# A change to a kernel

A Trainium2 kernel in Tile for eight cores. Each change is traced through the code before it is run; then its result is given, and at the end why.

## The inputs

From the reference program:

~~~python
D_MODEL = 1024
BATCH = 1
SEQ = 128
DEPTH = 1
DEC_BATCH = 1
DEC_SEQ = 1024
PAST_LEN = 128
GRID_W = 64
POOL_GROUPS = 4
POOL_GROUP_DIM = D_MODEL // 8
POOL_DIM = POOL_GROUPS * POOL_GROUP_DIM
POOL_WINDOWS = (2, 4, 8, 16)
DN_HEADS = 8
DN_HEAD_DIM = D_MODEL // DN_HEADS
DN_DIM = DN_HEADS * DN_HEAD_DIM
CONV_K = 5
CHUNK = 64
N_BRANCH = 2
N_EXPERTS = 16
EXPERT_DIM = D_MODEL
EC_FACTOR = 2
EPS = 1e-6
OFF_POOL = 0
OFF_Q = OFF_POOL + POOL_DIM
OFF_K = OFF_Q + DN_DIM
OFF_V = OFF_K + DN_DIM
OFF_G = OFF_V + DN_DIM
OFF_BETA = OFF_G + DN_DIM
OFF_ALPHA = OFF_BETA + 2 * DN_HEADS
OFF_MERGE = OFF_ALPHA + 2 * DN_HEADS
IN_COLS = OFF_MERGE + N_BRANCH * D_MODEL
kernel_name = "hybrid_pool_deltanet_ec_diffusion_step"
~~~

The reference program's inputs, by name, type and shape, before any split over the cores:

~~~text
x_prompt: bfloat16 [1, 128, 1024]
x_sample: bfloat16 [1, 1024, 1024]
state_dn_fwd: bfloat16 [1, 1, 8, 128, 128]
state_dn_bwd: bfloat16 [1, 1, 8, 128, 128]
c: bfloat16 [1, 1024]
c_ctx: bfloat16 [1024]
ada_w: bfloat16 [1, 1024, 6144]
ada_b: bfloat16 [1, 6144]
norm1_g: bfloat16 [1, 1024]
norm2_g: bfloat16 [1, 1024]
w_in: bfloat16 [1, 1024, 6688]
pool_w: bfloat16 [1, 4, 128, 128]
pool_scale: bfloat16 [1, 512]
pool_proj: bfloat16 [1, 512, 1024]
dn_conv: bfloat16 [1, 5, 3072]
dn_a_log: bfloat16 [1, 2, 8]
dn_dt_bias: bfloat16 [1, 2, 8]
dn_onorm_g: bfloat16 [1, 128]
dn_proj: bfloat16 [1, 1024, 1024]
w_out: bfloat16 [1, 1024, 1024]
router_w: bfloat16 [1, 1024, 16]
exp_w_gate: bfloat16 [1, 16, 1024, 1024]
exp_w_up: bfloat16 [1, 16, 1024, 1024]
exp_w_down: bfloat16 [1, 16, 1024, 1024]
final_norm_g: bfloat16 [1024]
~~~

## The kernel

This version passes the check below. Parts that the changes do not touch are left out, as marked.

~~~python
import numpy as np
from concourse import mybir, bass
F32 = mybir.dt.float32
F16 = mybir.dt.float16
BF = mybir.dt.bfloat16
ACT = mybir.ActivationFunctionType
OP = mybir.AluOpType
AX = mybir.AxisListType
ALL = [list(range(8))]
EIGHT = ("core_a", "core_b", "hbm")
DBG = False
WIN = (2, 4, 8, 16)
def input_shard_spec():
    return {
        "exp_w_gate": (None, EIGHT, None, None),
        "exp_w_up": (None, EIGHT, None, None),
        "exp_w_down": (None, EIGHT, None, None),
    }
def _win(L, w):
    t = np.arange(L)
    lo = np.clip(t - w // 2, 0, L)
    hi = np.clip(t + w // 2, 0, L)
    m = np.zeros((L, L), np.float64)
    for i in range(L):
        m[i, lo[i]:hi[i]] = 1.0 / (hi[i] - lo[i])
    return m
def _consts():
    P = 128
# ... lines 29 to 42 left out
    c16["iota"] = np.tile(r[None, :], (P, 1)).astype(float)
# ... lines 44 to 51 left out
    def cat(c, dt):
        off, o = {}, 0
        for n in c:
            off[n] = o
            o += c[n].shape[1]
        return np.concatenate([c[n] for n in c], 1).astype(dt), off
# ... lines 58 to 66 left out
def kernel(tc, ins, outs):
    nc = tc.nc
    V, S, G, PE = nc.vector, nc.scalar, nc.gpsimd, nc.tensor
# ... lines 70 to 74 left out
    def dbg(name, ap):
        if not DBG:
            return
        t = nc.dram_tensor("dbg_" + name, list(ap.shape), ap.dtype)
        nc.sync.dma_start(out=t[:], in_=ap)
    pid = nc.partition_id()
    def coll(shared, sends):
        with tc.collective(replica_groups=ALL, shared_outs=[o for o, _, _ in sends], sems=1) as cc:
            (recv,) = cc.sems
            n = 0
            for o, i, kw in sends:
                n += cc.remote_dma_broadcast_einops(o, i, remote_sem=recv, **kw)
            cc.wait_inc(recv, n, acquire=[o for o, _, _ in sends])
    def coll_rs(out, in_, pat):
        with tc.collective(replica_groups=ALL, shared_outs=[out], shared_ins=[in_], sems=1) as cc:
            (recv,) = cc.sems
            n = cc.remote_dma_broadcast_einops(out, in_, remote_sem=recv, reduce=pat, op=OP.add)
            cc.wait_inc(recv, n, acquire=[out], acquire_for_writing=[in_])
    import contextlib
    with contextlib.ExitStack() as es:
        pers = es.enter_context(tc.tile_pool(name="pers", bufs=1))
        es.enter_context(tc.manual_schedule())
        psum = es.enter_context(tc.tile_pool(name="psum", bufs=8, space=bass.MemoryType.PSUM))
        def ps(cols=512, dt=F32, p=128):
            return psum.tile([p, cols], dt, name="ps", tag="ps")
        def T(pool, shape, dt, name, tag=None):
            return pool.tile(list(shape), dt, name=name, tag=tag or name)
        flip = [0]
        def evac(out, in_):
            flip[0] ^= 1
            if flip[0]:
                V.tensor_copy(out, in_)
            else:
                S.activation(out, in_, ACT.Copy)
        def r3(ap, n, f=128):
            return ap[:, 0:n * f].rearrange("p (j f) -> p j f", f=f)
        C16 = T(pers, a16.shape, F16, "C16")
        C32 = T(pers, a32.shape, F32, "C32")
        def c16(n):
            return C16[:, off16[n]:off16[n] + 128]
        def c32(n):
            return C32[:, off32[n]:off32[n] + 128]
        id16, id32, ones32, iota, ones16 = c16("ident"), c32("ident"), c32("ones"), c16("iota"), c16("ones")
        iotap = C32[:, off32["iotap"]:off32["iotap"] + 1]
        def cstart(sends):
            cm = tc.collective(replica_groups=ALL, shared_outs=[o for o, _, _ in sends], sems=1)
            cc = cm.__enter__()
            (recv,) = cc.sems
            n = 0
            for o, i, kw in sends:
                n += cc.remote_dma_broadcast_einops(o, i, remote_sem=recv, **kw)
            return cm, cc, recv, n, [o for o, _, _ in sends]
        def cwait(h):
            cm, cc, recv, n, o = h
            cc.wait_inc(recv, n, acquire=o)
            cm.__exit__(None, None, None)
        def cmulti(outs_, n):
            cm = tc.collective(replica_groups=ALL, shared_outs=outs_, sems=n)
            return cm, cm.__enter__()
        def csend(hm, i, sends):
            hm_cm, cc = hm
            return i, sum(cc.remote_dma_broadcast_einops(o, a_, remote_sem=cc.sems[i], **kw) for o, a_, kw in sends), [o for o, _, _ in sends]
        def cget(hm, w):
            i, n, o = w
            hm[1].wait_inc(hm[1].sems[i], n, acquire=o)
        def after(loads, h):
            for ld in loads:
                tc.add_manual_dep(ld.ins, h[1].last_trigger.ins.name, mybir.DependencyInfo(mybir.DependencyClass.Sync, mybir.DependencyReason.DATA), reason="send first")
        neghalf = T(pers, [128, 160], F32, "neghalf")
        V.memset(neghalf[:], -0.5)
        def rsqrt(out, in_, p=128):
            n = in_.shape[-1]
            G.tensor_tensor(out=out, in0=in_, in1=neghalf[0:p, 0:n], op=OP.pow)
# ... lines 148 to 153 left out
        recvP = T(pers, [64, 8, 144], F16, "recvP")
# ... lines 155 to 160 left out
        LB = T(pers, [128, 2, 16], F32, "LB")
        gF = T(pers, [128, 1024], BF, "gF")
        stS = T(pers, [128, 2, 128], BF, "stS")
        wp = es.enter_context(tc.tile_pool(name="wp", bufs=1))
        Wmh_ = T(wp, [128, 9, 1024], BF, "Wmh", tag="s2")
        Wdn_ = T(wp, [128, 9, 1024], BF, "Wdn", tag="s3")
        Wmh, Wdn = Wmh_[:, 0:8, :], Wdn_[:, 0:8, :]
        win = ins["w_in"][0].rearrange("(k p) f -> p k f", p=128)
        es2 = es.enter_context(contextlib.ExitStack())
        with tc.tile_pool(name="sh", bufs=1, side="right") as sh, contextlib.ExitStack() as fs:
            fl = contextlib.ExitStack()
            lp = fl.enter_context(tc.tile_pool(name="lp", bufs=1, side="left"))
            fa = contextlib.ExitStack()
            fr = fa.enter_context(tc.tile_pool(name="front", bufs=1, side="left"))
            xst = fa.enter_context(tc.tile_pool(name="xst", bufs=2, side="left"))
# ... lines 176 to 179 left out
            def rowload(q, r, lo, n, ap):
                q.dma_start(out=r[lo:lo + n, :], in_=ap.rearrange("(a b) -> a b", b=128))
            def xtile(t):
                xt = xst.tile([128, 1024], BF, name="xt", tag="xt", bufs=9)
                dma(out=xt[:], in_=ins["x_sample"][0, 128 * t:128 * t + 128, :] if t < 8 else ins["x_prompt"][0])
                return xt
            def halfload(dst, src):
                return [dma(out=dst[:, 0:8, 512 * q:512 * q + 512], in_=src[:, :, 512 * q:512 * q + 512]) for q in range(2)]
            W = {}
            def wload(pool, nm, e, tag=None, slots=8, h=None, cols_=None):
                if cols_:
                    w = T(pool, [128, cols_], BF, nm + str(e), tag)
                    W[nm, e] = w[:, 0:8192].rearrange("p (k f) -> p k f", k=8)
                else:
                    w = T(pool, [128, slots, 1024], BF, nm + str(e), tag)
                    W[nm, e] = w[:, 0:8, :]
                ld = halfload(W[nm, e], ins["exp_w_" + nm][0, e].rearrange("(k p) f -> p k f", p=128))
                if h is not None:
                    after(ld, h)
# ... lines 199 to 245 left out
            def lateload():
                Wpp = T(wp, [128, 4, 1024], BF, "Wpp", tag="s4")
                Wml = T(wp, [128, 8320], BF, "Wml", tag="s1")[:, 0:8192].rearrange("p (k f) -> p k f", k=8)
                halfload(Wml, win[:, :, 4640:5664])
                dma(out=Wpp[:], in_=ins["pool_proj"][0].rearrange("(k p) f -> p k f", p=128))
                return Wpp, Wml
            def warm(n):
                p = ps()
                for _ in range(n):
                    PE.matmul(p[:, 0:128], lhsT=id16, rhs=id16, start=True, stop=True)
# ... lines 256 to 267 left out
            def ada(w, nm, c0, g0):
                pm = ps()
                for m in range(nm):
                    for k in range(8):
                        PE.matmul(pm[:, 2 * m:2 * m + 2], lhsT=w[:, k, 128 * m:128 * m + 128], rhs=cnd[:, k, :], start=(k == 0), stop=(k == 7))
                mine = T(sh, [128, 2 * nm], F32, "mine%d" % g0)
                V.tensor_tensor(out=mine[:].rearrange("p (m a) -> p m a", a=2), in0=pm[:, 0:2 * nm].rearrange("p (m a) -> p m a", a=2),
                                in1=cols[:, c0:c0 + nm].unsqueeze(2).to_broadcast([128, nm, 2]), op=OP.add)
                return [(mod[:, g0:g0 + 8 * nm, :].rearrange("p (r m) a -> p r (m a)", r=8), mine[:], dict(repeat="R p f -> S p R f"))]
# ... lines 277 to 283 left out
            def sq(t):
                if t in (1, 5, 7):
                    jk = xst.tile([128, 1024], F16, name="jky", tag="jky", bufs=1)
                    V.scalar_tensor_tensor(out=jk[:], in0=xts[t][:], scalar=1.0, in1=xts[t][:], op0=OP.mult, op1=OP.mult, accum_out=ssx[:, t:t + 1])
                else:
                    jk = xst.tile([128, 1024], F16, name="jkx", tag="jkx", bufs=1)
                    S.activation(jk[:], xts[t][:], ACT.Square, accum_out=ssx[:, t:t + 1])
            def rs(lo, n):
                V.tensor_scalar(out=ssx[:, lo:lo + n], in0=ssx[:, lo:lo + n], scalar1=1.0 / 1024, scalar2=1e-6, op0=OP.mult, op1=OP.add)
                rsqrt(rx[:, lo:lo + n], ssx[:, lo:lo + n])
            def xn(t):
                xns[t] = xst.tile([128, 1024], F16, name="xn", tag="xn", bufs=5)
                V.tensor_scalar(out=xns[t][:], in0=xts[t][:], scalar1=rx[:, t:t + 1], scalar2=None, op0=OP.mult)
            def tp4(t0):
                bs = [ps(1024, F16) for _ in range(4)]
                for t in range(4):
                    for k in range(8):
                        o = 512 * (k % 2) + 128 * t
                        PE.transpose(bs[k // 2][:, o:o + 128], xns[t0 + t][:, 128 * k:128 * k + 128], id16)
                tps[t0] = bs
            def mod4(t0):
                for k in range(8):
                    o, i = h1[:, k, 128 * t0:128 * t0 + 512], tps[t0][k // 2][:, 512 * (k % 2):512 * (k % 2) + 512]
                    if k in (0, 1, 4, 5):
                        V.tensor_scalar(out=o, in0=i, scalar1=A1[:, k, 0:1], scalar2=mod[:, k, 0:1], op0=OP.mult, op1=OP.add)
                    else:
                        S.activation(o, i, ACT.Identity, scale=A1[:, k, 0:1], bias=mod[:, k, 0:1])
            def tp8():
                tps[8] = [ps(1024, F16), ps(1024, F16)]
                for k in range(8):
                    PE.transpose(tps[8][k % 2][:, 128 * k:128 * k + 128], xns[8][:, 128 * k:128 * k + 128], id16)
            def mod8():
                for k in range(8):
                    o, i = h1[:, k, 1024:1152], tps[8][k % 2][:, 128 * k:128 * k + 128]
                    if k % 2:
                        S.activation(o, i, ACT.Identity, scale=A1[:, k, 1:2], bias=mod[:, k, 1:2])
                    else:
                        V.tensor_scalar(out=o, in0=i, scalar1=A1[:, k, 1:2], scalar2=mod[:, k, 1:2], op0=OP.mult, op1=OP.add)
            pqs, pgs = {}, {}
            def projq(m, lo, n):
                p = pqs[m, lo] = ps()
                for k in range(8):
                    PE.matmul(p[:, 0:n], lhsT=Wq[:, k, m, :], rhs=h1[:, k, lo:lo + n], start=(k == 0), stop=(k == 7))
            def evq(m, lo, n, eng):
                o = 2 + lo if lo < 1024 else 1030
                if eng is S:
                    S.activation(prj[:, m, o:o + n], pqs[m, lo][:, 0:n], ACT.Copy)
                else:
                    V.tensor_copy(prj[:, m, o:o + n], pqs[m, lo][:, 0:n])
            def projg(t, nt):
                p = ps()
                for j in range(nt):
                    for k in range(8):
                        PE.matmul(p[:, 196 * j:196 * j + 196], lhsT=h1[:, k, 128 * (t + j):128 * (t + j) + 128], rhs=Wg[:, k, :], start=(k == 0), stop=(k == 7))
                pgs[t] = p[:, 0:196 * nt].rearrange("p (j f) -> p j f", f=196), nt
            def evg(t):
                pv, nt = pgs[t]
                S.activation(sgo[:, t:t + nt, :], pv[:, :, 0:128], ACT.Silu)
                V.tensor_copy(ab[:, t:t + nt, :], pv[:, :, 128:132])
                V.tensor_copy(u[:, t:t + nt, :], pv[:, :, 132:196])
# ... lines 344 to 349 left out
            sc = T(sh, [128, 3, 18], F16, "sc")
            qkt = T(lp, [128, 4, 9, 128], F16, "qkt")
            qn, kn, knT, qnT = qkt[:, 0], qkt[:, 1], qkt[:, 2], qkt[:, 3]
            X, XT = {}, {}
            def m3(b):
                return c16("m%d" % b).unsqueeze(1).to_broadcast([128, 3, 128])
            cps = {}
            def conv(t):
                base = 128 * t if t < 8 else 1028
                p = ps()
                for m in (1, 0, 2):
                    for j in range(5):
                        PE.matmul(p[:, 128 * m:128 * m + 128], lhsT=prj[:, m, base + j:base + j + 128], rhs=dg[:, 5 * m + j, :], start=(j == 0), stop=(j == 4))
                cps[t] = p
            def csilu(t):
                S.activation(qkv[:, t, :], cps[t][:, 0:384], ACT.Silu)
            def nrm(t):
                for m in range(2):
                    jk = lp.tile([128, 128], F16, name="jks", tag="jks", bufs=2)
                    q = qkv[:, t, 128 * m:128 * m + 128]
                    V.scalar_tensor_tensor(out=jk[:], in0=q, scalar=(128.0 if m == 0 else 1.0), in1=q, op0=OP.mult, op1=OP.mult, accum_out=ssq[:, t, m:m + 1])
            def bcf(ap):
                return ap.unsqueeze(2).to_broadcast([128, ap.shape[1], 128])
            rq16 = T(sh, [128, 9, 2], F16, "rq16")
            def nrm2(t0):
                sl = slice(t0, t0 + 3)
                V.tensor_tensor(out=ssq[:, sl, :], in0=ssq[:, sl, :], in1=epsT[:], op=OP.add)
                G.tensor_tensor(out=rq16[:, sl, :].rearrange("p t m -> p (t m)"), in0=ssq[:, sl, :].rearrange("p t m -> p (t m)"), in1=neghalf[:, 0:6], op=OP.pow)
            def nrm3(t0):
                sl = slice(t0, t0 + 3)
                V.tensor_tensor(out=kn[:, sl, :], in0=qkv[:, sl, 128:256], in1=bcf(rq16[:, sl, 1]), op=OP.mult)
                V.tensor_tensor(out=qn[:, sl, :], in0=qkv[:, sl, 0:128], in1=bcf(rq16[:, sl, 0]), op=OP.mult)
            kps = {}
            def ktr(t0):
                p = kps[t0] = ps(1024, F16)
                for j in range(3):
                    PE.transpose(p[:, 128 * j:128 * j + 128], kn[:, t0 + j, :], id16)
                    PE.transpose(p[:, 384 + 128 * j:512 + 128 * j], qn[:, t0 + j, :], id16)
                V.tensor_copy(qkt[:, 2:4, t0:t0 + 3, :], p[:, 0:768].rearrange("p (m j f) -> p m j f", m=2, f=128))
            def kkm(t0):
                pk = ps()
                pq = ps()
                for j in range(3):
                    t = t0 + j
                    PE.matmul(pk[:, 128 * j:128 * j + 128], lhsT=knT[:, t, :], rhs=knT[:, t, :], start=True, stop=True)
                    PE.matmul(pq[:, 128 * j:128 * j + 128], lhsT=knT[:, t, :], rhs=qnT[:, t, :], start=True, stop=True)
                kps[t0] = pk, pq
            def scl(t0):
                sl = slice(t0, t0 + 3)
                for d in range(2):
                    xl = slice(9 * d + t0, 9 * d + t0 + 3)
                    V.scalar_tensor_tensor(out=sc[:, 0, xl], in0=eg[:, xl], scalar=-1.0, in1=rq16[:, sl, 1], op0=OP.mult, op1=OP.mult)
                    V.tensor_tensor(out=sc[:, 1, xl], in0=kd[:, xl], in1=rq16[:, sl, 1], op=OP.mult)
                    V.tensor_tensor(out=sc[:, 2, xl], in0=eg[:, xl], in1=rq16[:, sl, 0], op=OP.mult)
                for d in range(2):
                    xl = slice(9 * d + t0, 9 * d + t0 + 3)
                    for n, (o, lo) in enumerate(((KW, 128), (kdec, 128), (qdec, 0))):
                        G.tensor_tensor(out=o[:, xl, :], in0=qkv[:, sl, lo:lo + 128], in1=bcf(sc[:, n, xl]), op=OP.mult)
            def mats(t0):
                pk, pq = kps[t0]
                pkb = iv.tile([128, 3, 128], F16, name="pkb", tag="pkb", bufs=2)
                pq16 = iv.tile([128, 3, 128], F16, name="pq16", tag="pq16", bufs=2)
                for j in range(3):
                    x = 9 + t0 + j
                    S.activation(pkb[:, j, :], pk[:, 128 * j:128 * j + 128], ACT.Copy, scale=nbeta[:, x:x + 1])
                S.activation(pq16[:], r3(pq, 3), ACT.Copy)
                kps[t0] = pk, pkb, pq16
            def matsd(t0):
                pk, pkb, pq16 = kps[t0]
                for j in range(3):
                    x = t0 + j
                    V.scalar_tensor_tensor(out=NLT[:, x, :], in0=dTs[t0][:, j, :], scalar=nbeta[:, x:x + 1], in1=pk[:, 128 * j:128 * j + 128], op0=OP.mult, op1=OP.mult)
                V.tensor_tensor(out=NLT[:, 9 + t0:12 + t0, :], in0=dTs[9 + t0][:], in1=pkb[:], op=OP.mult)
                for d in range(2):
                    x0 = 9 * d + t0
                    G.tensor_tensor(out=attT[:, x0:x0 + 3, :], in0=dTs[x0][:], in1=pq16[:], op=OP.mult)
                xas = []
                for d in range(2):
                    x0 = 9 * d + t0
                    xas.append(iv.tile([128, 3, 128], F16, name="xa", tag="xa", bufs=2))
                    V.tensor_tensor(out=xas[d][:], in0=NLT[:, x0:x0 + 3, :], in1=m3(1), op=OP.mult)
                for d in range(2):
                    x0 = 9 * d + t0
                    XT[x0] = iv.tile([128, 3, 128], F16, name="XT", tag="XT")
                    V.tensor_tensor(out=XT[x0][:], in0=xas[d][:], in1=id16.unsqueeze(1).to_broadcast([128, 3, 128]), op=OP.add)
            def xini(t0):
                for d in range(2):
                    x0 = 9 * d + t0
                    X[x0] = iv.tile([128, 3, 128], F16, name="X", tag="X")
                    p = ps(1024, F16)
                    for j in range(3):
                        PE.transpose(p[:, 128 * j:128 * j + 128], XT[x0][:, j, :], id16)
                    S.activation(X[x0][:], r3(p, 3), ACT.Copy)
            alB = T(sh, [128, 2, 2], BF, "alB")
            sq(0), sq(1)
# ... lines 445 to 479 left out
            projq(2, 0, 512)
            dg = T(lp, [128, 15, 128], F16, "dg")
            for j in range(15):
                G.tensor_scalar(out=dg[:, j, :], in0=id16, scalar1=cols[:, 42 + j:43 + j], scalar2=0.0, op0=OP.mult, op1=OP.add)
# ... lines 484 to 501 left out
            def d2(ap):
                return ap[:].rearrange("p (d t) -> p d t", d=2)
# ... lines 504 to 515 left out
            pg = ps()
            PE.matmul(pg[:, 0:9], lhsT=c32("trif"), rhs=gg[:, 0:9], start=True, stop=True)
            PE.matmul(pg[:, 9:18], lhsT=c32("trib"), rhs=gg[:, 9:18], start=True, stop=True)
            PE.matmul(pg[:, 18:36], lhsT=ones32, rhs=gg[:], start=True, stop=True)
            gc = T(sh, [128, 36], F32, "gc")
            ngc = T(sh, [128, 18], F32, "ngc")
# ... lines 522 to 541 left out
            def dt(t0):
                for d in range(2):
                    x0 = 9 * d + t0
                    pb = ps()
                    dT = lp.tile([128, 3, 128], F16, name="dT", tag="dT", bufs=6)
                    PE.matmul(pb[:, 0:384], lhsT=gst[:], rhs=selb[:, 18 + x0:21 + x0].unsqueeze(2).to_broadcast([128, 3, 128]), start=True, stop=False)
                    for j in range(3):
                        PE.matmul(pb[:, 128 * j:128 * j + 128], lhsT=selb[:, x0 + j:x0 + j + 1].to_broadcast([128, 128]), rhs=gst[:], start=False, stop=False)
                    PE.matmul(pb[:, 0:384], lhsT=idbf[:], rhs=mkb[:, d, :].unsqueeze(1).to_broadcast([128, 3, 128]), start=False, stop=True)
                    S.activation(dT[:], r3(pb, 3), ACT.Exp)
                    dTs[x0] = dT
# ... lines 553 to 557 left out
            projq(1, 1024, 128), projq(0, 1024, 128), projq(2, 1024, 128)
            evq(2, 512, 512, V)
            for m in (1, 0, 2):
                evq(m, 1024, 128, V)
            V.tensor_copy(hown[:, :, 0:128], h1[:, :, bass.ds(pid * 128, 128)])
            V.tensor_copy(hown[:, :, 128:144], h1[:, :, bass.ds(pid * 16 + 1024, 16)])
            dbg("h1", h1[:])
            fa.close()
            fr = fl.enter_context(tc.tile_pool(name="front2", bufs=1, side="left", reuse_waits="tile"))
            bl = fs.enter_context(tc.tile_pool(name="bl", bufs=1, side="right", reuse_waits="tile"))
            iv = fl.enter_context(tc.tile_pool(name="inv", bufs=7, side="left", reuse_waits="tile"))
            KW = T(bl, [128, 18, 128], F16, "KW")
            kdec = T(bl, [128, 18, 128], F16, "kdec")
            qdec = T(bl, [128, 18, 128], F16, "qdec")
            attT = T(bl, [128, 18, 128], F16, "attT")
            NLT = T(fr, [128, 18, 128], F16, "NLT")
            XF = T(bl, [128, 18, 128], F16, "XF")
            def merge(W, o, c0, n):
                p = ps()
                for j in range(n):
                    for k in range(8):
                        PE.matmul(p[:, 144 * j:144 * j + 144], lhsT=W[:, k, 128 * (c0 + j):128 * (c0 + j) + 128], rhs=hown[:, k, :], start=(k == 0), stop=(k == 7))
                S.activation(tA[:, o + c0:o + c0 + n, :], r3(p, n, 144), ACT.Tanh, scale=0.5)
            xin = {}
            def poolmm():
                sendP = T(lp, [64, 8, 144], F16, "sendP")
                pps = [ps(), ps(), ps()]
                for n in range(2):
                    for t in range(8):
                        PE.matmul(pps[n][0:64, :], lhsT=u[:, t, :], rhs=Pm[:, 1024 * t + 512 * n:1024 * t + 512 * n + 512], start=(t == 0), stop=(t == 7))
                PE.matmul(pps[2][0:64, 0:128], lhsT=u[:, 8, :], rhs=Pm[:, 8192:8320], start=True, stop=True)
                for n in range(2):
                    S.activation(sendP[:, 4 * n:4 * n + 4, 0:128], pps[n][0:64, :].rearrange("p (r t) -> p r t", r=4), ACT.Copy)
                V.tensor_copy(sendP[:, :, 128:144], pps[2][0:64, 0:128].rearrange("p (r t) -> p r t", r=8))
                hP = cstart([(recvP[:], sendP[:], dict(rearrange="R p S f -> S p R f"))])
                xin["hP"] = hP
            def cv(t):
                conv(t)
                csilu(t)
            cv(0), cv(1), cv(2)
            nrm(0), nrm(1), nrm(2)
            nrm2(0)
            cv(3), cv(4)
            nrm(3), nrm(4)
            nrm3(0)
            cv(5)
            nrm(5)
            nrm2(3)
            cv(6)
            ktr(0)
            nrm(6)
            cv(7)
            kkm(0)
            nrm(7)
            cv(8)
            mats(0)
            nrm3(3)
            nrm(8)
            nrm2(6)
            poolmm()
            ktr(3)
            matsd(0)
            kkm(3)
            mats(3)
            merge(Wmh, 8, 0, 3)
            xini(0)
            nrm3(6)
            ktr(6)
            kkm(6)
            merge(Wmh, 8, 3, 3)
            matsd(3)
            mats(6)
            xini(3)
            merge(Wmh, 8, 6, 2)
            matsd(6)
            xini(6)
            dbg("qkv", qkv[:])
            dbg("NLT", NLT[:])
            Wout = []
            def wout():
                Wout.append(T(wp, [128, 8320], BF, "Wout", tag="s1")[:, 0:8192].rearrange("p (k f) -> p k f", k=8))
                halfload(Wout[0], ins["w_out"][0].rearrange("(k p) f -> p k f", p=128))
            pT = T(sh, [128, 4, 144], F16, "pT")
            def poolw():
                p = ps()
                p_ = ps()
                for g in range(4):
                    q = (p, p_)[g // 2][:, 144 * (g % 2):144 * (g % 2) + 144]
                    for h in range(2):
                        PE.matmul(q, lhsT=Wpw[:, 2 * g + h, :], rhs=recvP[:, 2 * g + h, :], start=(h == 0), stop=(h == 1))
                for g in range(4):
                    q = (p, p_)[g // 2][:, 144 * (g % 2):144 * (g % 2) + 144]
                    V.tensor_scalar(out=pT[:, g, :], in0=q, scalar1=cols[:, 38 + g:39 + g], scalar2=None, op0=OP.mult)
            def poolp(c0, n):
                pa = ps()
                for j in range(n):
                    cs = slice(128 * (c0 + j), 128 * (c0 + j) + 128)
                    for k in range(4):
                        PE.matmul(pa[:, 144 * j:144 * j + 144], lhsT=xin["W"][0][:, k, cs], rhs=pT[:, k, :], start=(k == 0), stop=(k == 3))
                V.scalar_tensor_tensor(out=aT[:, c0:c0 + n, :], in0=tA[:, c0:c0 + n, :], scalar=1.0, in1=r3(pa, n, 144), op0=OP.add, op1=OP.mult)
            WrA = T(pers, [128, 8, 2, 16], F32, "WrA")
            G1h = T(pers, [128, 8, 2], F32, "G1h")
            def small():
                V.scalar_tensor_tensor(out=A2[:], in0=mod[:, 32:40, :], scalar=1.0, in1=cols[:, 30:38].unsqueeze(2).to_broadcast([128, 8, 2]), op0=OP.add, op1=OP.mult)
                V.tensor_scalar(out=G1h[:], in0=mod[:, 16:24, :], scalar1=0.5, scalar2=None, op0=OP.mult)
                V.tensor_copy(Wr[:], Wr16[:])
                for a in range(2):
                    V.tensor_tensor(out=WrA[:, :, a, :], in0=Wr[:], in1=A2[:, :, a:a + 1].to_broadcast([128, 8, 16]), op=OP.mult)
            LBr = T(sh, [2, 16], F32, "LBr")
            def small2():
                p = ps()
                for k in range(8):
                    PE.matmul(p[0:2, 0:16], lhsT=mod[:, 24 + k, :], rhs=Wr[:, k, :], start=(k == 0), stop=(k == 7))
                V.tensor_copy(LBr[:], p[0:2, 0:16])
            def small3():
                p = ps()
                for a in range(2):
                    PE.matmul(p[:, 16 * a:16 * a + 16], lhsT=id32[0:2, a:a + 1].to_broadcast([2, 128]), rhs=LBr[:], start=True, stop=True)
                V.tensor_copy(LB[:].rearrange("p a e -> p (a e)"), p[:, 0:32])
            def sgon():
                V.tensor_tensor(out=sgo[:], in0=sgo[:], in1=onB[:].unsqueeze(1).to_broadcast([128, 9, 128]), op=OP.mult)
            def xtr():
                p1 = ps(1024, BF)
                p2 = ps(1024, BF)
                for k in range(8):
                    PE.transpose(p1[:, 128 * k:128 * k + 128], xs[:, 128 * k:128 * k + 128], idbf[:])
                    PE.transpose(p2[:, 16 * k:16 * k + 16], xp[:, 128 * k:128 * k + 128], idbf[0:16, 0:16])
                V.tensor_copy(xT[:, :, 0:128], p1[:].rearrange("p (k t) -> p k t", k=8))
                V.tensor_copy(xT[:, :, 128:144], p2[:, 0:128].rearrange("p (k t) -> p k t", k=8))
                cwait(xin["hP"])
                xin["hM"] = cstart(ada(adaB, 4, 18, 16))
                xin["W"] = lateload()
            def g0load():
                wload(wp, "gate", 0, "s2", 9)
            fills = {2: [xtr, lambda: [scl(t) for t in (0, 6, 3)]], 4: [lambda: cwait(xin["hM"]), g0load], 8: [poolw, lambda: merge(xin["W"][1], 0, 0, 3), small],
                     16: [lambda: merge(xin["W"][1], 0, 3, 3), small2], 32: [lambda: merge(xin["W"][1], 0, 6, 2), small3, sgon, wout], 64: []}
            order = [0, 15, 3, 12, 6, 9]
            halves = (order[0:3], order[3:6])
            Ys, offs = {}, {}
            def offm(h, b):
                for x0 in h:
                    offs[x0] = iv.tile([128, 3, 128], F16, name="off", tag="off", bufs=7)
                    V.tensor_tensor(out=offs[x0][:], in0=NLT[:, x0:x0 + 3, :], in1=m3(b), op=OP.mult)
            def ystep(h, b):
                for x0 in h:
                    py = ps()
                    for j in range(3):
                        PE.matmul(py[:, 128 * j:128 * j + 128], lhsT=offs[x0][:, j, :], rhs=X[x0][:, j, :], start=True, stop=True)
                    Ys[x0] = iv.tile([128, 3, 128], F16, name="Y", tag="Y", bufs=6)
                    S.activation(Ys[x0][:], r3(py, 3), ACT.Copy)
            def xstep(h, b):
                for x0 in h:
                    Y = Ys[x0]
                    if b < 64:
                        px = ps()
                        X2 = iv.tile([128, 3, 128], F16, name="X", tag="X")
                        for j in range(3):
                            js = slice(128 * j, 128 * j + 128)
                            PE.matmul(px[:, js], lhsT=XT[x0][:, j, :], rhs=Y[:, j, :], start=True, stop=False)
                            PE.matmul(px[:, js], lhsT=id16, rhs=X[x0][:, j, :], start=False, stop=True)
                        S.activation(X2[:], r3(px, 3), ACT.Copy)
                        X[x0] = X2
                    pxt = ps()
                    for j in range(3):
                        PE.matmul(pxt[:, 128 * j:128 * j + 128], lhsT=Y[:, j, :], rhs=XT[x0][:, j, :], start=True, stop=True)
                    XT2 = iv.tile([128, 3, 128], F16, name="XT", tag="XT") if b < 64 else XF[:, x0:x0 + 3, :]
                    V.tensor_tensor(out=XT2[:, :, :], in0=r3(pxt, 3), in1=XT[x0][:], op=OP.add)
                    XT[x0] = XT2
            A, B = halves
            offm(A, 2)
            offm(B, 2)
            b = 2
            while b < 128:
                ystep(A, b)
                ystep(B, b)
                xstep(A, b)
                if b < 64:
                    offm(A, 2 * b)
                    offm(B, 2 * b)
                xstep(B, b)
                for f in fills[b]:
                    f()
                b *= 2
            fl.close()
            ex = es2.enter_context(tc.tile_pool(name="ex", bufs=1, side="left", reuse_waits="tile"))
            wload(ex, "up", 0, "u0", 9)
            wload(ex, "down", 0)
            bl = fs.enter_context(tc.tile_pool(name="bl2", bufs=1, side="right", reuse_waits="tile"))
            UW = T(bl, [128, 18, 256], F16, "UW")
            NQ = T(bl, [128, 8, 512], F16, "NQ")
            S16 = T(bl, [128, 18, 128], F16, "S16")
            S32 = T(bl, [128, 2, 128], F32, "S32")
            sendO = T(bl, [128, 8, 144], F16, "sendO")
            og = T(bl, [128, 9, 128], F16, "og")
            so = T(bl, [128, 9], F32, "so")
            ro = T(bl, [128, 9], F32, "ro")
            def xx(i):
                return (i, 16 - i) if i < 8 else (8, 17)
            def solve(i):
                p = ps()
                for n, x in enumerate(xx(i)):
                    PE.matmul(p[:, 256 * n:256 * n + 128], lhsT=XF[:, x, :], rhs=qkv[:, x % 9, 256:384], start=True, stop=True)
                    if i < 8:
                        PE.matmul(p[:, 256 * n + 128:256 * n + 256], lhsT=XF[:, x, :], rhs=KW[:, x, :], start=True, stop=True)
                w = 256 if i < 8 else 128
                for n, x in enumerate(xx(i)):
                    S.activation(UW[:, x, 0:w], p[:, 256 * n:256 * n + w], ACT.Copy, scale=beta[:, x:x + 1])
            def trans(i):
                p = ps()
                for n, x in enumerate(xx(i)):
                    o = 256 * n
                    PE.matmul(p[:, o:o + 128], lhsT=UW[:, x, 128:256], rhs=kdec[:, x, :], start=True, stop=True)
                    PE.matmul(p[:, o + 128:o + 256], lhsT=qdec[:, x, :], rhs=id16, start=True, stop=False)
                    PE.matmul(p[:, o + 128:o + 256], lhsT=UW[:, x, 128:256], rhs=attT[:, x, :], start=False, stop=True)
                if i % 2:
                    V.tensor_copy(NQ[:, i, :], p[:])
                else:
                    S.activation(NQ[:, i, :], p[:], ACT.Copy)
            def chain(i):
                pp = []
                for d, x in enumerate(xx(i)):
                    p = ps()
                    PE.matmul(p[:, 0:128], lhsT=kdec[:, x, :], rhs=UW[:, x, 0:128], start=True, stop=False)
                    PE.matmul(p[:, 0:128], lhsT=NQ[:, i, 256 * d:256 * d + 128], rhs=S16[:, x, :], start=False, stop=True)
                    pp.append(p)
                for d, x in enumerate(xx(i)):
                    V.scalar_tensor_tensor(out=S32[:, d, :], in0=S32[:, d, :], scalar=dl[:, x:x + 1], in1=pp[d][:, 0:128], op0=OP.mult, op1=OP.add)
                for d, x in enumerate(xx(i)):
                    S.activation(S16[:, x + (1 if d == 0 else -1), :], S32[:, d, :], ACT.Copy)
            ops = {}
            def outp(tt):
                p = ps()
                for j, t in enumerate(tt):
                    seq = []
                    for d in range(2):
                        x = 9 * d + t
                        seq.append((attT[:, x, :], UW[:, x, 0:128]))
                        if t < 8:
                            i = t if d == 0 else 7 - t
                            seq.append((NQ[:, i, 256 * d + 128:256 * d + 256], S16[:, x, :]))
                    for i, (l, r) in enumerate(seq):
                        PE.matmul(p[:, 128 * j:128 * j + 128], lhsT=l, rhs=r, start=(i == 0), stop=(i == len(seq) - 1))
                for j, t in enumerate(tt):
                    jk = bl.tile([128, 128], F16, name="jko", tag="jko", bufs=2)
                    S.activation(jk[:], p[:, 128 * j:128 * j + 128], ACT.Square, accum_out=so[:, t:t + 1])
                ops[tt] = p
            def outs_(tt):
                p = ops[tt]
                lo, st = tt[0], (tt[-1] - tt[0] if len(tt) > 1 else 1)
                sl = slice(lo, lo + st * len(tt) - (st - 1), st)
                V.tensor_scalar(out=so[:, sl], in0=so[:, sl], scalar1=1.0 / 128, scalar2=1e-6, op0=OP.mult, op1=OP.add)
                rsqrt(ro[:, sl], so[:, sl])
            def outg(tt):
                p = ops[tt]
                for j, t in enumerate(tt):
                    V.scalar_tensor_tensor(out=og[:, t, :], in0=p[:, 128 * j:128 * j + 128], scalar=ro[:, t:t + 1], in1=sgo[:, t, :], op0=OP.mult, op1=OP.mult)
            for d in range(2):
                V.tensor_copy(S32[:, d, :], st0[:, d, :])
                V.tensor_copy(S16[:, 0 if d == 0 else 16, :], st0[:, d, :])
            solve(0), solve(1)
            trans(0)
# ... lines 819 to 821 left out
            for i in range(7):
                for n in ((3, 8), (4,), (5,), (6,), (7,))[i] if i < 5 else ():
                    solve(n)
                chain(i)
# ... lines 826 to 833 left out
                if i >= 3:
                    tt = (3, 4) if i == 3 else (6 - i, i + 1)
                    outp(tt)
                    pend.append(tt)
# ... lines 838 to 847 left out
            for t in (3, 4, 2, 5, 1, 6, 8, 0, 7):
                PE.transpose(pa_[:, 128 * t:128 * t + 128] if t < 8 else pb_[:, 0:128], og[:, t, :], id16)
            V.tensor_copy(sendO[:, 1:4, 0:128], pa_[:, 128:512].rearrange("p (j f) -> p j f", f=128))
            S.activation(sendO[:, 4:7, 0:128], pa_[:, 512:896].rearrange("p (j f) -> p j f", f=128), ACT.Copy)
            V.tensor_copy(sendO[:, :, 128:144], pb_[:, 0:128].rearrange("p (j f) -> p j f", f=16))
            S.activation(sendO[:, 0, 0:128], pa_[:, 0:128], ACT.Copy)
            V.tensor_copy(sendO[:, 7, 0:128], pa_[:, 896:1024])
            dbg("og", og[:])
            hO = cstart([(recvO[:], sendO[:], dict(rearrange="R p S f -> S p R f"))])
            poolp(0, 3), poolp(3, 3), poolp(6, 2)
            for d in range(2):
                x = 9 * d + 8
                p = ps()
                PE.matmul(p[:, 0:128], lhsT=kdec[:, x, :], rhs=UW[:, x, 0:128], start=True, stop=True)
                evac(stS[:, d, :], p[:, 0:128])
            cwait(hO)
        bk = es.enter_context(tc.tile_pool(name="bk", bufs=1, side="right", reuse_waits="tile"))
        bt = es.enter_context(tc.tile_pool(name="bt", bufs=2, side="right", reuse_waits="tile"))
        wload(ex, "gate", 1, None, 8, hO)
        Wout = Wout[0]
        TK = ((0, slice(0, 128)), (1, slice(128, 144)))
        def bcm(ap, tk):
            return ap.to_broadcast([128, ap.shape[1], tk.stop - tk.start])
        GRP = ((0, 3), (3, 3), (6, 2))
        x1T = T(bk, [128, 8, 144], F32, "x1T")
        mx = T(bk, [128, 8, 144], F16, "mx")
        for c0, n in GRP:
# ... lines 875 to 879 left out
            m2 = bt.tile([128, 3, 144], F16, name="m2", tag="m2")
# ... lines 881 to 883 left out
        for h in range(2):
            p = ps()
            for j in range(4):
                PE.matmul(p[:, 128 * j:128 * j + 128], lhsT=mod[:, 28 - 4 + 4 * h + j, 0:1].to_broadcast([128, 128]), rhs=id32, start=True, stop=True)
            S.activation(B2b[:, 512 * h:512 * h + 512], p[:], ACT.Copy)
        nid = T(bk, [128, 128], F16, "nid")
        V.tensor_scalar(out=nid[:], in0=id16, scalar1=-1.0, scalar2=None, op0=OP.mult)
        nxt = T(bk, [128, 9], F32, "nxt")
        for t in range(9):
            V.tensor_scalar(out=nxt[:, t:t + 1], in0=iotap, scalar1=-1.0, scalar2=(1023.0 - 128 * t if t < 8 else 127.0), op0=OP.mult, op1=OP.add)
        dbg("mx", mx[:])
        xa = T(bk, [128, 8, 144], BF, "xa", tag="h16")
        RT = ((128, 0), (16, 128))
# ... lines 897 to 906 left out
        def sqx(i, h, lo, hi):
            jk = bt.tile([128, 512], F16, name="jk2", tag="jk2")
            S.activation(jk[:, lo:hi], px[h][:, lo:hi], ACT.Square, accum_out=sx[:, i:i + 1])
            jk = bt.tile([128, 512], F16, name="jk2", tag="jk2")
            S.activation(jk[0:16, lo:hi], pxp[h][0:16, lo:hi], ACT.Square, accum_out=sxp[:, i:i + 1])
        def routers(c0, n):
            for k in range(c0, c0 + n):
                PE.matmul(prl[0], lhsT=x1T[:, k, 0:128], rhs=WrA[:, k, 0, :], start=(k == 0), stop=(k == 7))
                PE.transpose(px[k // 4][:, 128 * (k % 4):128 * (k % 4) + 128], x1T[:, k, 0:128], id32)
                PE.transpose(pxp[k // 4][0:16, 128 * (k % 4):128 * (k % 4) + 128], x1T[:, k, 128:144], id32)
            if c0 == 0:
                sqx(0, 0, 0, 384)
            elif c0 == 3:
                sqx(1, 0, 384, 512), sqx(2, 1, 0, 256)
            else:
                sqx(3, 1, 256, 512)
        for i, (c0, n) in enumerate(GRP):
            pa = ps() if i else pa0
            for j in range(n):
                cs = slice(128 * (c0 + j), 128 * (c0 + j) + 128)
# ... lines 927 to 934 left out
            for k in range(c0, c0 + n):
                for a, tk in TK:
                    if k % 2:
                        S.activation(xa[:, k, tk], x1T[:, k, tk], ACT.Copy, scale=A2[:, k, a:a + 1])
                    else:
                        G.tensor_scalar(out=xa[:, k, tk], in0=x1T[:, k, tk], scalar1=A2[:, k, a:a + 1], scalar2=0.0, op0=OP.mult, op1=OP.add)
        routers(*GRP[2])
# ... lines 942 to 952 left out
        V.tensor_reduce(out=rts[0][:, 2:3], in_=sx[:], axis=AX.X, op=OP.add)
        V.tensor_reduce(out=rts[1][0:16, 2:3], in_=sxp[:], axis=AX.X, op=OP.add)
# ... lines 955 to 959 left out
        for a, np_, rt, lg, dst in R01:
            V.tensor_reduce(out=rt[0:np_, 2:3], in_=lg[0:np_, :], axis=AX.X, op=OP.max, negate=True)
        for a, np_, rt, lg, dst in R01:
            S.activation(dst[:], lg[0:np_, :], ACT.Exp, bias=rt[0:np_, 2:3], accum_out=rt[0:np_, 3:4])
# ... lines 964 to 968 left out
        HA = T(wp, [128, 9, 1024], F16, "HA", tag="s3")
        hH = cmulti([affA[:, 0:8, :], affA[:, 8, :], HA[:, 0:8, :], HA[:, 8, :]], 3)
        wA = csend(hH, 0, [(affA[:, 0:8, :], aff[:], dict(repeat="R p f -> S p R f")),
                           (affA[:, 8, :], affp[:], dict(repeat="R p f -> S (R p) f"))])
        mh = T(bk, [128, 1024], F16, "mh")
        mhp = T(bk, [16, 1024], F16, "mhp")
# ... lines 975 to 983 left out
        for h in range(2):
            S.activation(x1[:, 512 * h:512 * h + 512], px[h][:], ACT.Copy)
            S.activation(x1p[:, 512 * h:512 * h + 512], pxp[h][0:16, :], ACT.Copy)
        V.tensor_tensor(out=hp[:], in0=xa[:, :, 128:144], in1=prb[:, 0:16].unsqueeze(1).to_broadcast([128, 8, 16]), op=OP.mult)
        V.tensor_tensor(out=hp[:], in0=hp[:], in1=mod[:, 24:32, 1:2].to_broadcast([128, 8, 16]), op=OP.add)
        wH0 = csend(hH, 1, [(HA[:, 0:8, :], mh[:], dict(repeat="R p f -> S p R f"))])
        cget(hH, wA)
        dbg("affA", affA[:])
# ... lines 992 to 996 left out
        SQ = T(bk, [128, 2, 1152], F16, "SQ")
        ST = T(bk, [128, 2, 1152], F16, "ST")
# ... lines 999 to 1001 left out
        def bcast(j):
            for t0, n in ((0, 4), (4, 4), (8, 1)):
                p = ps()
                for i in range(n):
                    PE.transpose(p[:, 128 * i:128 * i + 128], af2[:, t0 + i, j:j + 1].to_broadcast([128, 128]), id32)
                if t0 == 4 and j == 0:
                    V.tensor_copy(affB[:, j, 512:1024], p[:])
                else:
                    S.activation(affB[:, j, 128 * t0:128 * (t0 + n)], p[:, 0:128 * n], ACT.Copy)
        cms = {}
        def compare(j):
            for t in range(9):
                a = af2[:, t, j:j + 1]
                w = 1024 - 128 * t if t < 8 else 128
                lo = 128 * t
                cm = cms[j, t] = T(bk, [128, w], F16, "cm%d" % t)
                V.scalar_tensor_tensor(out=cm[:, 0:128], in0=affB[:, j, lo:lo + 128], scalar=a, in1=c16("triu"), op0=OP.is_le, op1=OP.mult, accum_out=rsum[:, j, 1, t:t + 1])
                if w > 128:
                    V.tensor_scalar(out=cm[:, 128:w], in0=affB[:, j, lo + 128:1024], scalar1=a, scalar2=None, op0=OP.is_le)
                    S.activation(jkr[:, 0:w - 128], cm[:, 128:w], ACT.Copy, accum_out=rsum[:, j, 0, t:t + 1])
            V.tensor_tensor(out=rsum[:, j, 1, :], in0=rsum[:, j, 1, :], in1=nxt[:], op=OP.subtract)
            V.tensor_tensor(out=ncnt[:, j, :], in0=rsum[:, j, 0, :], in1=rsum[:, j, 1, :], op=OP.add)
# ... lines 1024 to 1038 left out
        def onehot(j):
            pr = prs[j]
            for h, n in ((0, 512), (1, 512), (2, 128)):
                V.tensor_scalar(out=SQ[:, j, 512 * h:512 * h + n], in0=pr[h][:, 0:n], scalar1=iotap, scalar2=None, op0=OP.is_equal)
            for h, n in ((0, 512), (1, 512), (2, 128)):
                G.tensor_tensor(out=ST[:, j, 512 * h:512 * h + n], in0=SQ[:, j, 512 * h:512 * h + n], in1=affB[:, j, 512 * h:512 * h + n], op=OP.mult)
# ... lines 1045 to 1058 left out
        def select(e):
            for c0, n in GRP:
                p = ps()
                for j in range(n):
                    cs = slice(128 * (c0 + j), 128 * (c0 + j) + 128)
                    for t in range(8):
                        PE.matmul(p[:, 144 * j:144 * j + 128], lhsT=HA[:, t, cs], rhs=Sm[:, e, t, :], start=(t == 0), stop=(t == 7))
                    PE.matmul(p[:, 144 * j + 128:144 * j + 144], lhsT=HA[:, 8, cs], rhs=Sp[:, e, :], start=True, stop=True)
                if c0 == 3:
                    V.tensor_copy(xsT[:, e, c0:c0 + n, :], r3(p, n, 144))
                else:
                    S.activation(xsT[:, e, c0:c0 + n, :], r3(p, n, 144), ACT.Copy)
        hids = {}
        def gu(e, c0, n):
# ... lines 1073 to 1081 left out
            sg = bt.tile([128, 432], F32, name="sg", tag="sg")
# ... lines 1083 to 1085 left out
        def down(e, c0):
            if c0 == 0:
                yTs[e] = T(bk, [128, 8, 144], F16, "yT", tag="h16")
            p = ps()
            for j in range(2):
                cs = slice(128 * (c0 + j), 128 * (c0 + j) + 128)
                for k in range(8):
                    PE.matmul(p[:, 144 * j:144 * j + 144], lhsT=W["down", e][:, k, cs], rhs=hids[e][:, k, :], start=(k == 0), stop=(k == 7))
            for a, tk in TK:
                V.tensor_tensor(out=yTs[e][:, c0:c0 + 2, tk], in0=r3(p, 2, 144)[:, :, tk], in1=bcm(mod[:, 40 + c0:42 + c0, a:a + 1], tk), op=OP.mult)
        yss = {}
        def ytr(e, h):
            if h == 0:
                yss[e] = T(bk, [128, 1024], F16, "ys", tag="mh"), T(bk, [16, 1024], F16, "ysp", tag="mhp")
            ys, ysp = yss[e]
            p1 = ps(1024, F16)
            for i in range(4):
                k = 4 * h + i
                PE.transpose(p1[:, 128 * i:128 * i + 128], yTs[e][:, k, 0:128], id16)
                PE.transpose(p1[0:16, 512 + 128 * i:640 + 128 * i], yTs[e][:, k, 128:144], id16)
            hs = slice(512 * h, 512 * h + 512)
            S.activation(ys[:, hs], p1[:, 0:512], ACT.Copy)
            V.tensor_copy(ysp[:, hs], p1[0:16, 512:1024])
        def ysends(e, hs):
            ys, ysp = yss[e]
            return [(ysA[e][:, 0:8, hs], ys[:, hs], dict(repeat="R p f -> S p R f")),
                    (ysA[e][:, 8, hs], ysp[:, hs], dict(repeat="R p f -> S (R p) f"))]
        ysA = {}
        def combine(e, h):
            hs = slice(512 * h, 512 * h + 512)
            pp = ps()
            PE.matmul(pp[0:16, :], lhsT=recvTp[:, e, :], rhs=ysA[e][:, 8, hs], start=True, stop=True)
            pf = ps()
            for r in range(8):
                PE.matmul(pf[:], lhsT=recvT[:, r, e, :], rhs=ysA[e][:, r, hs], start=(r == 0), stop=(r == 7))
            V.tensor_tensor(out=x1p[:, hs], in0=x1p[:, hs], in1=pp[0:16, :], op=OP.add)
            V.tensor_tensor(out=x1[:, hs], in0=x1[:, hs], in1=pf[:], op=OP.add)
# ... lines 1123 to 1183 left out
        FN = ((0, x1, yo, 128), (1, x1p, yop, 16))
        def fsq(h):
            hs = slice(512 * h, 512 * h + 512)
            for a, xx, oo, np_ in FN[::-1]:
                jk = bt.tile([128, 512], F16, name="jk2", tag="jk2")
                S.activation(jk[0:np_, :], xx[:, hs], ACT.Square, accum_out=sf[0:np_, a, h:h + 1])
            for a, xx, oo, np_ in FN:
                (G if a else V).tensor_tensor(out=xx[:, hs], in0=xx[:, hs], in1=gF[0:np_, hs], op=OP.mult)
# ... lines 1192 to 1207 left out
~~~

## The check

Each version is built for the chip and then run in the instruction-level simulator with its race detector on. The run must end, and the outputs must be finite and agree with the reference within bounds. A version can fail by a data race, a semaphore race, a deadlock, NaN or inf, wrong values, a read of memory that it has not written, or a refusal by the build. The simulator fills memory that was never written with NaN and refuses most reads of bytes that still belong to an earlier tile. Tile gives a tile its slot at its first write; tiles of one tag take their slots in the order in which the code first writes them, while other ready work may be reordered; a deadlock over slots is found when the kernel is built. The race detector takes semaphore waits and drains, with what follows from them, as order. Queue order serves between TensorE's matmuls and transposes, except in the row-tile case below; on another engine it does not order a compute instruction's write after an earlier compute instruction's read, whatever the distance. It also counts as data races, when nothing orders them, two engines on one PSUM bank and 32-partition quadrant, reads included; two matmuls from different row tiles of one tiling mode into one bank and quadrant; and two Pool instructions in which different Q7 cores both read or both write the same 16 partitions, the cores being counted from each operand's start partition. A wait on an engine's compute instruction covers its earlier compute instructions. Most reads of SBUF or PSUM bytes last written under another tensor's name are refused, padding included.

## Change 1, to the kernel above

~~~diff
--- before.py
+++ after.py
@@ -579,18 +579,17 @@
                         PE.matmul(p[:, 144 * j:144 * j + 144], lhsT=W[:, k, 128 * (c0 + j):128 * (c0 + j) + 128], rhs=hown[:, k, :], start=(k == 0), stop=(k == 7))
                 S.activation(tA[:, o + c0:o + c0 + n, :], r3(p, n, 144), ACT.Tanh, scale=0.5)
             xin = {}
-            def poolmm():
-                sendP = T(lp, [64, 8, 144], F16, "sendP")
-                pps = [ps(), ps(), ps()]
-                for n in range(2):
-                    for t in range(8):
-                        PE.matmul(pps[n][0:64, :], lhsT=u[:, t, :], rhs=Pm[:, 1024 * t + 512 * n:1024 * t + 512 * n + 512], start=(t == 0), stop=(t == 7))
-                PE.matmul(pps[2][0:64, 0:128], lhsT=u[:, 8, :], rhs=Pm[:, 8192:8320], start=True, stop=True)
-                for n in range(2):
-                    S.activation(sendP[:, 4 * n:4 * n + 4, 0:128], pps[n][0:64, :].rearrange("p (r t) -> p r t", r=4), ACT.Copy)
-                V.tensor_copy(sendP[:, :, 128:144], pps[2][0:64, 0:128].rearrange("p (r t) -> p r t", r=8))
-                hP = cstart([(recvP[:], sendP[:], dict(rearrange="R p S f -> S p R f"))])
-                xin["hP"] = hP
+            sendP = T(lp, [64, 8, 144], F16, "sendP")
+            def poolmm(n):
+                p = ps()
+                for t in range(8):
+                    PE.matmul(p[0:64, :], lhsT=u[:, t, :], rhs=Pm[:, 1024 * t + 512 * n:1024 * t + 512 * n + 512], start=(t == 0), stop=(t == 7))
+                S.activation(sendP[:, 4 * n:4 * n + 4, 0:128], p[0:64, :].rearrange("p (r t) -> p r t", r=4), ACT.Copy)
+                if n:
+                    p = ps()
+                    PE.matmul(p[0:64, 0:128], lhsT=u[:, 8, :], rhs=Pm[:, 8192:8320], start=True, stop=True)
+                    S.activation(sendP[:, :, 128:144], p[0:64, 0:128].rearrange("p (r t) -> p r t", r=8), ACT.Copy)
+                    xin["hP"] = cstart([(recvP[:], sendP[:], dict(rearrange="R p S f -> S p R f"))])
             def cv(t):
                 conv(t)
                 csilu(t)
@@ -609,28 +608,26 @@
             cv(7)
             kkm(0)
             nrm(7)
+            mats(0)
             cv(8)
-            mats(0)
             nrm3(3)
+            poolmm(0)
             nrm(8)
             nrm2(6)
-            poolmm()
             ktr(3)
             matsd(0)
+            merge(Wmh, 8, 0, 3)
             kkm(3)
             mats(3)
-            merge(Wmh, 8, 0, 3)
+            nrm3(6)
+            poolmm(1)
+            ktr(6)
             xini(0)
-            nrm3(6)
-            ktr(6)
+            matsd(3)
+            merge(Wmh, 8, 3, 3)
             kkm(6)
-            merge(Wmh, 8, 3, 3)
-            matsd(3)
             mats(6)
             xini(3)
-            merge(Wmh, 8, 6, 2)
-            matsd(6)
-            xini(6)
             dbg("qkv", qkv[:])
             dbg("NLT", NLT[:])
             Wout = []
@@ -691,8 +688,8 @@
                 wload(wp, "gate", 0, "s2", 9)
             fills = {2: [xtr, lambda: [scl(t) for t in (0, 6, 3)]], 4: [lambda: cwait(xin["hM"]), g0load], 8: [poolw, lambda: merge(xin["W"][1], 0, 0, 3), small],
                      16: [lambda: merge(xin["W"][1], 0, 3, 3), small2], 32: [lambda: merge(xin["W"][1], 0, 6, 2), small3, sgon, wout], 64: []}
-            order = [0, 15, 3, 12, 6, 9]
-            halves = (order[0:3], order[3:6])
+            first = ([0, 9, 3], [12, 6, 15])
+            last = ([0, 15, 3], [12, 6, 9])
             Ys, offs = {}, {}
             def offm(h, b):
                 for x0 in h:
@@ -723,18 +720,25 @@
                     XT2 = iv.tile([128, 3, 128], F16, name="XT", tag="XT") if b < 64 else XF[:, x0:x0 + 3, :]
                     V.tensor_tensor(out=XT2[:, :, :], in0=r3(pxt, 3), in1=XT[x0][:], op=OP.add)
                     XT[x0] = XT2
-            A, B = halves
+            A, B = first
             offm(A, 2)
-            offm(B, 2)
+            merge(Wmh, 8, 6, 2)
+            matsd(6)
+            ystep(A, 2)
+            offm(B[0:2], 2)
+            xini(6)
+            offm(B[2:3], 2)
             b = 2
             while b < 128:
-                ystep(A, b)
+                if b > 2:
+                    ystep(A, b)
                 ystep(B, b)
                 xstep(A, b)
+                A, B = last if b == 32 else first
                 if b < 64:
                     offm(A, 2 * b)
                     offm(B, 2 * b)
-                xstep(B, b)
+                xstep(first[1] if b < 64 else B, b)
                 for f in fills[b]:
                     f()
                 b *= 2
~~~

### Trace

1. The hunks in order.
 - Hunk 1: `poolmm()` becomes `poolmm(n)`. `sendP` is created outside it. The three banks of `pps` become one `ps()` per half plus one for the prompt. The prompt evacuation moves from `V.tensor_copy` to `S.activation`. `cstart` runs only for n=1.
 - Hunk 2: `mats(0)`, `poolmm`, `merge`, `xini`, `matsd` and `nrm3` are reordered. The final `merge(Wmh, 8, 6, 2)`, `matsd(6)` and `xini(6)` leave this block. Tags touched: `ps`, `pkb`, `pq16`, `xa`, `X`, `XT`.
 - Hunk 3: `order`/`halves` become `first` and `last`.
 - Hunk 4: the moved calls are interleaved with step 2. The loop reassigns `A, B` between the two `xstep` calls. Tags touched: `ps`, `xa`, `off`, `Y`, `X`, `XT`; buffer `XF`.

2. Is `sendP` whole when it is sent? n=0 writes slots 0:4 in columns 0:128, n=1 writes slots 4:8, and the last `S.activation` writes columns 128:144 of all eight slots. `cstart` follows that write in the same call, and `poolmm(0)` comes before `poolmm(1)`. The whole [64, 8, 144] is written under that name. ScalarE reading fp32 PSUM and writing fp16 SBUF is legal. `cwait(xin["hP"])` sits in `xtr`, which runs after step 2, so the handle exists by then. Sound.

3. Can the PSUM ring of 8 stall while `pk` is held from `kkm` to `matsd`?
 - `kkm(0)` to `matsd(0)`: pk, pq, `cv(8)`, `poolmm(0)`, `ktr(3)`: five tiles.
 - `kkm(3)` to `matsd(3)`: pk, pq, two in `poolmm(1)`, `ktr(6)`, two in `xini(0)`: seven tiles.
 - `kkm(6)` to `matsd(6)`: pk, pq, two in `xini(3)`, one in `merge(Wmh, 8, 6, 2)`: five tiles.
 Every hold stays below eight, so no ninth tile has to wait for a reader written later.

4. `pkb` and `pq16` have two slots each. The third pair is written in `mats(6)`, and the first pair is last read in `matsd(0)`, well before it. `xa` also has two slots: each `matsd` writes both and reads both. `mats(0)` still follows `kkm(0)`, and `nrm3(6)` still precedes `ktr(6)`. No cycle in these tags.

5. The `XT` ring has seven slots, written 0, 9 (`matsd(0)`), 3, 12 (`matsd(3)`), 6, 15 (`matsd(6)`). `X` has the same order through `xini`. This is the order of `first`.
 - In `xstep([0,9,3], 2)`, X2 for 0 takes slot 6.
 - X2 for 9 takes slot 0, whose old X[0] was last read by the `px` matmuls of 0.
 - X2 for 3 takes slot 1, last read for 9. In the second half, 12, 6 and 15 take slots 2, 3 and 4, each already released.
 The steps b=4 to 32 keep the same order, so both rings rotate cleanly.

6. `off` has seven slots. At b=2 the order is 0, 9, 3, then 12, 6, then 15 (slots 0 to 5). `offm(B[0:2], 2)` needs NLT of 12 (from `matsd(3)`) and of 6 (from `matsd(6)`, two calls earlier). At b=4, x0=0 takes slot 6 and 9 reuses slot 0, read by the preceding `ystep(A, 2)`. `Y` has six slots. At b=4, Y[0] reuses the slot read in `xstep(A, 2)`. At b=64 the order changes to 0, 15, 3, 12, 6, 9, but all six older Y were already read in the two `xstep` calls of b=32. No slot deadlock.

7. Does the reassignment of `A, B` choose the right halves on every trip?
 - b=2: `ystep(B)` with [12,6,15], `xstep(A)` with [0,9,3], then `A, B = first`, `offm` for 4, and `xstep(first[1], 2)`. All six are covered.
 - b=4, 8, 16: the same.
 - b=32: `xstep([0,9,3])`, then `A, B = last`. `offm([0,15,3], 64)` and `offm([12,6,9], 64)` follow, then `xstep(first[1], 32)` with [12,6,15]. All six are covered.
 - b=64: `ystep` on [0,15,3] and on [12,6,9], then `xstep([0,15,3], 64)`. Next comes `A, B = last if b == 32 else first`; b is 64, so the pair becomes `first`. The next call is `xstep(first[1] if b < 64 else B, b)`. B was rebound just above, so it is `[12, 6, 15]` and not `[12, 6, 9]`.

8. What does that last trip write? At b=64, `XT2` is `XF[:, x0:x0 + 3, :]`. The first call writes XF 0:3, 15:18 and 3:6. The second writes 12:15, 6:9, and 15:18 a second time, with XT[15] now being that XF slice, so the correction is applied twice there. For x0=9 no call runs: Y[9] was computed and never read, and XF 9:12 is never written. The pool `bl` holds one `XF` tile, and no other printed line writes it.

9. Who reads XF 9:12? `solve(i)` uses `lhsT=XF[:, x, :]` with `xx(i) = (i, 16 - i)`. The loop calls `solve(5)` (x=11), `solve(6)` (x=10) and `solve(7)` (x=9). At `solve(5)` the matmul loads 128 columns of XF that nothing has written under that name. Those bytes are either NaN fill or the remains of an earlier tile, depending on what lay there before. Reading them is a fault on any schedule, because the write does not exist.

10. Does something else stop it sooner? The second pass over 15 reads and writes XF 15:18 with an add in place. The matmuls and the VectorE add go through tracked tiles, so Tile orders them. This makes `solve(0)` (x=16) numerically wrong, but finite and silent until the final comparison. The moved `merge` still reads `Wmh` before `g0load` in `fills[4]` overwrites tag `s2`. Nothing earlier refuses or hangs.

11. Weighing. The rings and PSUM counts give no reason for a deadlock. The certain fault is the rebinding at b=64, which leaves `XF[:, 9:12, :]` unwritten. The double update of block 15 would give wrong values, but only the end comparison would show it. The read of unwritten bytes at `solve(5)` should be met first.

Verdict before the run: it reads memory that it has not written, or goes out of bounds (chance of passing: 3 in 100).

### Result

The version read memory that it had not written, or went out of bounds.

~~~text
concourse.bass_interp.WorkerFailure: Worker process crashed during simulation: 1 (exit code 1), 2 (exit code 1), 3 (exit code 1), 4 (exit code 1), 5 (exit code 1), 6 (exit code 1), 7 (exit code 1), 8 (exit code 1)
Worker 1 raised RuntimeError: Attempt to read data for sbuf tensor XF_780 (id: 112) accessed memory that's uninitialized
(The other workers' errors are in this exception's `raised`, and on stderr.)
~~~

## Trying a fix

Steps 7 to 9 found this. The message's `XF_780` is the tile `XF`; its name fits the never-written `XF[:, 9:12, :]`, left out because `B` is rebound at b=64. A repair can keep `last` bound through that trip, by putting the rebinding under `if b < 64`.

~~~diff
--- before.py
+++ after.py
@@ -735,6 +735,6 @@
                 ystep(B, b)
                 xstep(A, b)
-                A, B = last if b == 32 else first
                 if b < 64:
+                    A, B = last if b == 32 else first
                     offm(A, 2 * b)
                     offm(B, 2 * b)
~~~

At b=64 `B` stays `[12, 6, 9]`, so `XF` gets all six groups once and block 15 only one correction. Trips b=2 to 32 are unchanged. At b=64 the new order writes no `X` or `XT` slot, and the reused `off` and `Y` slots have been read by b=32. The remaining risk is a race behind the read of `XF`, which the first fault could hide. Chance of passing: 88 in 100.

The patched version passed the check.

The run confirms that the patched version, not run on a chip, writes what `solve` reads and that its reordered prologue has no race or slot cycle that the check sees. It does not confirm which slice the failing read named, nor each moved call tested alone. The patch cures the fault: it adds no order, and it keeps the `first` and `last` orders, the interleaved step 2 and the split `poolmm`. Nothing of the change is given up.

## Why change 1 failed

For most reads, a slice that a consumer reads must be written first, under that tensor's name. This comes from the check's rule on unwritten memory, and the code shows that the write of `XF[:, 9:12, :]` is missing. Before the change `A, B = halves` was bound once, ahead of the loop, so `ystep` and `xstep` took the same groups on every trip.

The result would be wrong on a chip too (not run): the code shows a needed result missing, so the matmul would consume leftover bytes, and block 15 would get its correction twice.

The trace in hindsight. Steps 7 to 9 decided it, and they hold. Recounted: the PSUM holds are five, seven and five of eight tiles; `first` matches the ring order 0, 9, 3, 12, 6, 15; `xx(5)`, `xx(6)` and `xx(7)` reach x=11, 10 and 9.

The message says that the memory is uninitialized. It does not name `solve(5)`; that stays likely. The second fault, block 15 updated twice (step 10), is gone from the patched version, where `B` is `[12, 6, 9]` at b=64. The patched version passed the check, which agrees with the slot counts of steps 3 to 6.

To carry over. When a loop rebinds the names of its work halves in mid-body, evaluate each use on the last trip after the rebinding, and list which slices of the output tile the final calls write against those the consumer reads.
